# A change to a kernel

A Trainium2 kernel in raw Bass. Each change is traced through the code before it is run; then its result is given, and at the end why.

## The inputs

From the reference program:

~~~python
D_MODEL = 1024
BATCH = 1
SEQ = 128
DEPTH = 2
DEC_BATCH = 1
DEC_SEQ = 512
PAST_LEN = 128
GRID_W = 64
HEAD_DIM = 64
N_HEADS = 8
N_KV_HEADS = 2
GROUP = N_HEADS // N_KV_HEADS
ATTN_W = N_HEADS * HEAD_DIM
KV_W = N_KV_HEADS * HEAD_DIM
WINDOW = 128
BLOCK = 128
HY_W = 512
FILT_EMB = 33
FILT_BANDS = (FILT_EMB - 1) // 2
FILT_HIDDEN = 64
D_FF = 2816
CONV_W = 3
ROPE_BASE = 10000.0
LN_EPS = 1e-5
DEEPNORM_ALPHA = (2 * DEPTH) ** 0.25
DEEPNORM_BETA = (8 * DEPTH) ** -0.25
IN_COLS = ATTN_W + 2 * KV_W + 3 * HY_W + 2 * D_MODEL
SPLITS = [ATTN_W, ATTN_W + KV_W, ATTN_W + 2 * KV_W, ATTN_W + 2 * KV_W + 3 * HY_W,
          ATTN_W + 2 * KV_W + 3 * HY_W + D_MODEL]
kernel_name = 'hybrid_dit_swa_hyena_deepnorm_step'
~~~

The reference program's inputs, by name, type and shape:

~~~text
x_prompt: float32 [1, 128, 1024]
x_sample: float32 [1, 512, 1024]
cache_k: float32 [1, 2, 128, 2, 64]
cache_v: float32 [1, 2, 128, 2, 64]
c: float32 [1, 1024]
c_ctx: float32 [1024]
w_ada: float32 [2, 1024, 6144]
b_ada: float32 [2, 6144]
w_in: float32 [2, 1024, 4352]
attn_sink: float32 [2, 8]
hy_conv_w: float32 [2, 3, 1536]
hy_conv_b: float32 [2, 1536]
filt_w1: float32 [2, 33, 64]
filt_b1: float32 [2, 64]
filt_freq1: float32 [2, 64]
filt_w2: float32 [2, 64, 64]
filt_b2: float32 [2, 64]
filt_freq2: float32 [2, 64]
filt_w3: float32 [2, 64, 1024]
hy_bias: float32 [2, 512]
w_pa: float32 [2, 512, 1024]
w_pb: float32 [2, 512, 1024]
w_out: float32 [2, 1024, 1024]
ln1_g: float32 [2, 1024]
ln1_b: float32 [2, 1024]
w_up: float32 [2, 1024, 5632]
ffn_conv_w: float32 [2, 3, 2816]
ffn_conv_b: float32 [2, 2816]
w_down: float32 [2, 2816, 1024]
ln2_g: float32 [2, 1024]
ln2_b: float32 [2, 1024]
~~~

## The kernel

This version passes the check below. Parts that the changes do not touch are left out, as marked.

~~~python
import math
from contextlib import ExitStack
import numpy as np
import concourse.bass as bass
from concourse import mybir
F32 = mybir.dt.float32
F32R = mybir.dt.float32r
BF16 = mybir.dt.bfloat16
ACT = mybir.ActivationFunctionType
ALU = mybir.AluOpType
P = 128
D_MODEL, DEPTH = 1024, 2
SEQ, DEC_SEQ, PAST = 128, 512, 128
HD, NH, NKV = 64, 8, 2
HY_W, D_FF = 512, 2816
ALPHA = (2 * DEPTH) ** 0.25
LN_EPS = 1e-5
KD = D_MODEL // P
NB = (SEQ + DEC_SEQ) // P
ROW = SEQ + DEC_SEQ + 4
HALF = ROW // 2
C0, L0 = 1, SEQ + 3
CTX, LAT = slice(C0, C0 + SEQ), slice(L0, L0 + DEC_SEQ)
NFF = D_FF // P
# ... lines 25 to 30 stand in the diff
DOWN_W = FH * P
F0_BLOCKS, F1_BLOCKS = 14, 16
GEMM = ([("q", 0), ("q", 1), ("k", 0), ("v", 0)] + [("z", i) for i in range(6)]
        + [("F", 1), ("F", 0), ("I", 0), ("F", 1), ("I", 1)]
        + [x for m in range(KD) for x in (("gate", m), ("proj", m))]
# ... lines 36 to 42 left out
def width(g):
# ... lines 44 to 46 left out
    return CHUNK if kind == "I" else WIDTH[kind]
def stream():
    order = [(0, "ada", s) for s in range(ADA_FIRST)]
    for layer in range(DEPTH):
        for g in range(NG):
            order.append((layer, "g", g))
            if layer == 0:
# ... lines 54 to 75 left out
NT = 2 * (SEQ + DEC_SEQ)
PAIRS = 5
SH1, SC1, G1, SH2, SC2, G2 = (8 * _i for _i in range(6))
KEYS = [[("own", 0, 1)], [("lat", 0, 2), ("ctx", 0, 1)], [("ctx", 0, 1), ("lat", 0, 3)],
        [("ctx", 0, 1), ("lat", 1, 3)], [("ctx", 0, 1), ("lat", 2, 2)]]
MASK_AT = [0, 2, 0, 0, 0]
TWO_PI_PARTS = (6.28125, 0.0019350051879882812, 3.0199159819120541e-07)
MAGIC = 12582912.0
KV_SPACE = 3 * HY_W
EVENTS = dict(
    params_in=16, trig_in=16, w3_in=16, win_in=16 * 4, mod_done=6, w_hi=NG, w_split=NG,
    h_hi=5 * KD, h_ready=4 * KD, hg_ready=KD, x_scaled=2 * KD,
    qkv_mm=10, qkv_out=10, rot_mm=5, rot_out=5, vt_mm=2, vt_out=4,
    z_mm=12, z_raw=12, z_acc=12, z_out=12, xu_ready=4,
    qk_mm=40, qk_out=40, soft_m=5, exp_out=40,
    pt_mm=40, pt_act=20, pt_dve=20, pv_mm=40, osb_out=5, ot_mm=5, at_hi=5, at_lo=5,
    filt_mm=10, filt_out=10, gs_src=10, gs_hi=10, gs_ready=10, gsp_mm=10, gsp_out=10,
# ... lines 93 to 100 left out
CREDIT = dict(w_split=2, down_mm=2, m_ready=1)
# ... lines 102 to 118 left out
class Counts:
    def __init__(self, order):
        self.order = order
        self.layer, self.n = 0, {}
    def start(self, layer):
        self.layer = layer
    def raised(self, event):
        self.n[event] = self.n.get(event, 0) + 1
        return 1
    def slot_of(self, g):
        return (self.layer * NG + g) % 2
    def due(self, event, n):
        return self.layer * EVENTS[event] + CREDIT.get(event, 0) + n
    def prev(self, event, n):
        return (self.layer - 1) * EVENTS[event] + CREDIT.get(event, 0) + n
    def now(self, event):
        return CREDIT.get(event, 0) + self.n[event]
    def end(self):
        for e, n in self.n.items():
            assert e == self.order or n == DEPTH * EVENTS[e], (e, n, EVENTS[e])
# ... lines 139 to 145 stand in the diff
        sem[n] = st.enter_context(nc.semaphore(n))
# ... lines 147 to 153 stand in the diff
    ident = sb("ident", [P, P])
    rot = sb("rot", [P, P])
    ones = sb("ones", [P, P])
    mask = sb("mask", [P, 5 * P], BF16)
    h2T = sb("h2T", [P, NT])
# ... lines 159 to 161 left out
    crow = sb("cond_by_row", [P, 2, D_MODEL])
    with ExitStack() as s:
        trig = sb("trig", [P, 2, DEC_SEQ], F32, s)
    with ExitStack() as s:
        prod = sb("prod", [P, 2, HY_W], F32, s)
    with ExitStack() as s:
        hsrc = sb("h_src_rows", [P, 2, ROW], F32, s)
    with ExitStack() as s:
# ... lines 170 to 172 left out
    with ExitStack() as s:
        rows0 = sb("mod_rows_first", [P, 4 * ADA_GROUP, P], F32, s)
        xin = sb("x_in", [P, NB, D_MODEL], F32, s)
# ... lines 176 to 180 left out
    with ExitStack() as s:
        yout = sb("y_rows", [P, NB, D_MODEL], F32, s)
    with ExitStack() as s:
        vhi = sb("v_hi", [P, 10, HY_W], F32R, s)
        vlo = sb("v_lo", [P, 10, HY_W], F32R, s)
    hhi = sb("h_hi", [P, KD, ROW], F32R)
    hlo = sb("h_lo", [P, KD, ROW], F32R)
    with ExitStack() as s:
        with ExitStack() as s2:
            q = sb("q", [P, 4, ROW], F32, s2)
        ath = sb("attn_hi", [P, 4, ROW], F32R, s)
# ... lines 192 to 197 stand in the diff
        with ExitStack() as s2:
            us = sb("u_spec", [P, 2, HY_W], F32, s2)
            uctx = sb("u_context", [P, HY_W], F32, s2)
        sb("k_v_space", [P, KV_SPACE], F32, s)
        atl = sb("attn_lo", [P, 4, ROW], F32R, s)
        with ExitStack() as s2:
            mlpv = sb("mlp_vec", [P, 4], F32, s2)
            turns2 = sb("sine_turns", [P, HY_W], F32, s2)
        x0c = sb("x0c", [P, NHY, ROW], F32, s)
        xu = sb("xu", [P, NHY, ROW], F32, s)
        with ExitStack() as s2:
# ... lines 209 to 216 stand in the diff
        with ExitStack() as s2:
            hyh = sb("hy_hi", [P, NHY, ROW], F32R, s2)
            hyl = sb("hy_lo", [P, NHY, ROW], F32R, s2)
        with ExitStack() as s2:
            gsp = sb("g_spec", [P, PAIRS, 2, HY_W], F32, s2)
            with ExitStack() as s3:
                filt = sb("filter_blocks", [P, 6, HY_W], F32, s3)
            with ExitStack() as s3:
                ureg = sb("u_blocks", [P, 4, HY_W], F32, s3)
                ufold = sb("u_fold", [P, 4, HY_W], F32, s3)
            yhi = sb("y_hi", [P, 2, 2, HY_W], F32R, s2)
            ylo = sb("y_lo", [P, 2, 2, HY_W], F32R, s2)
    with ExitStack() as s:
        sb("attn_space", [P, 4 * ROW], F32, s)
        with ExitStack() as s2:
            mlb = sb("merged_lo_end", [P, 2, ROW], F32R, s2)
        sb("k_v_space2", [P, KV_SPACE], F32, s)
        with ExitStack() as s2:
            m2_mid = sb("mean_squares", [P, ROW], F32, s2)
# ... lines 236 to 239 left out
    with ExitStack() as s:
        sums = sb("sums", [P, 2, ROW], F32, s)
        sq = sb("squares", [P, 2, ROW], F32, s)
        acth = sb("act_hi", [P, FH, ROW], F32R, s)
# ... lines 244 to 251 stand in the diff
        return mla[:, d, :] if d < KD - 2 else mlb[:, d - KD + 2, :]
    gp = st.enter_context(nc.psum_tensor("gemm_psum", [P, 4, 512], F32))
    ax = st.enter_context(nc.psum_tensor("aux_psum", [P, 4, 512], F32))
    def y_banks(b):
# ... lines 256 to 299 left out
    STREAM = stream()
    STEP = {item: n for n, item in enumerate(STREAM)}
# ... lines 302 to 312 left out
    def _(sp):
        lane = Counts(None)
        due = lane.due
        sp.dma_start(cs[:, :, :], A["cond"]).then_inc(sem["cond_in"], 16)
        for n, (L, what, i) in enumerate(STREAM):
            lane.start(L)
            if n == 2:
                sp.dma_start(ident[:, :], A["ident"]).then_inc(sem["x_in"], 16)
                sp.dma_start(xin[:, 0, :], A["x_prompt"][0]).then_inc(sem["x_in"], 16)
                sp.dma_start(xin[:, 1:NB, :], A["x_sample"][0].rearrange("(b p) d -> p b d", p=P))\
                    .then_inc(sem["x_in"], 16)
# ... lines 324 to 331 stand in the diff
                    sp.wait_ge(sem["ada_t"], 4 * (ADA_LATER.index((before[0], before[2])) + 1))
                else:
                    sp.wait_ge(sem["w_split"], NG * before[0] + CREDIT["w_split"] + before[2] + 1)
            if what == "ada":
                src, w = A["ada"][i] if L == 0 and i < ADA_FIRST else A["ada_t"][L, i], CHUNK
            elif GEMM[i][0] in "FI":
# ... lines 338 to 344 stand in the diff
            dst = A["y_prompt"][0] if b == 0 else A["y_sample"][0, P * (b - 1):P * b, :]
            sp.dma_start(dst, yout[:, b, :]).then_inc(sem["y_dma"], 16)
        sp.wait_ge(sem["y_dma"], 16 * NB)
    @block.tensor
    def _(pe):
# ... lines 350 to 359 stand in the diff
        for t in range(4):
            if t >= 2:
                pe.wait_ge(sem["row_first"], t - 1)
            ada(t)
        pe.wait_ge(sem["x_in"], 16 * 3)
# ... lines 365 to 373 left out
        for n, (a, b) in enumerate(cols):
# ... lines 375 to 377 left out
            for t in range(4 + 2 * n, 6 + 2 * n):
                pe.wait_ge(sem["row_first"], t - 1)
                ada(t)
        for t in range(10, 4 * ADA_GROUP):
            pe.wait_ge(sem["row_first"], t - 1)
            ada(t)
        for t in range(4 * ADA_GROUP):
            pe.wait_ge(sem["row_first"], t + 1)
            tr(ax[:, 3, 2 * t:2 * t + 2], rows0[0:2, t, :], ident[0:2, 0:2]).then_inc(sem["col_mm"], 1)
# ... lines 387 to 389 left out
        lane = Counts(None)
        due, raised, now, slot_of = lane.due, lane.raised, lane.now, lane.slot_of
        def tile(g, c, blocks, off, moving, event, ready=None):
# ... lines 393 to 397 left out
            for kk in range(blocks):
                if ready:
                    ready(kk)
                for n, (w, lo) in enumerate(((whi[s], False), (whi[s], True), (wlo[s], False))):
# ... lines 402 to 407 left out
        def tile_half(g, c, blocks, off, moving, event, hf, ready=None):
            t, s = TILES.index((g, c)), slot_of(g)
            for kk in range(blocks):
                if ready:
                    ready(kk)
                for n, (w, lo) in enumerate(((whi[s], False), (whi[s], True), (wlo[s], False))):
# ... lines 414 to 417 left out
        def tile_both(g, c, blocks, off, moving, event, ready=None):
# ... lines 419 to 423 left out
            for kk in range(blocks):
                if ready:
                    ready(kk)
                for n, (w, lo) in enumerate(((whi[s], False), (whi[s], True), (wlo[s], False))):
# ... lines 428 to 433 left out
        def opening(g0, event, banks, free, base, between):
            for hf in range(2):
                for p_ in range(2):
                    g = g0 + p_
                    s = slot_of(g)
                    if hf == 0:
                        pe.wait_ge(sem["w_split"], due("w_split", g + 1))
                    free(hf, p_)
                    for kk in range(KD):
                        if p_ == 0:
                            pe.wait_ge(sem["h_ready"], due("h_ready", base + KD * hf + kk + 1))
                        for c in range(2):
                            for n, (w, lo) in enumerate(((whi[s], False), (whi[s], True), (wlo[s], False))):
# ... lines 447 to 453 left out
        def both(g, moving, event, ready, each=False):
# ... lines 455 to 457 left out
            for kk in range(KD):
                ready(kk)
                for c in range(2):
                    for n, (w, lo) in enumerate(((whi[s], False), (whi[s], True), (wlo[s], False))):
# ... lines 462 to 469 left out
        def h_gemm(g, tiles, event, fresh=False):
            pe.wait_ge(sem["w_split"], due("w_split", g + 1))
# ... lines 472 to 476 left out
        def qk(b, n0, n1):
            for n in range(n0, n1):
# ... lines 479 to 486 left out
                for kd, f, m in KEYS[b]:
                    rhs = {"own": lambda: k[pr, 0, CTX], "ctx": lambda: kcT[pr, :],
# ... lines 489 to 523 left out
        def spectrum(pair_, places, bank, event):
            s = slot_of(gF + 1) if pair_ < 3 else slot_of(gF if event == "gsp_mm" else gF + 3)
            nk = len(places)
            for o in range(2):
# ... lines 528 to 530 left out
                for kb, pl in enumerate(places):
                    blk = (4 * pair_ + 2 * o + kb) if pair_ < 3 else (8 * (pair_ - 3) + 4 * o + kb)
                    cols_ = slice(P * blk, P * (blk + 1))
                    for n, (w, v) in enumerate(((whi, vhi), (whi, vlo), (wlo, vhi))):
# ... lines 535 to 537 left out
        def inverse(pair_, slot, first, final):
            ys = Y_SLOT[pair_]
            pe.wait_ge(sem["y_ready"], due("y_ready", 2 * pair_ + 2))
            for j in range(NHY):
                for o in range(2):
                    at = 512 * (2 * ((pair_ - 1) % 2) + o)
                    for n, (y, w) in enumerate(((yhi, whi), (yhi, wlo), (ylo, whi))):
# ... lines 545 to 559 left out
        for L in range(DEPTH):
            lane.start(L)
            def q_free(hf, p_):
                if hf:
                    pe.wait_ge(sem["qkv_out"], due("qkv_out", 2 * p_ + 2))
                elif L:
                    for m in (KD - 2, KD - 1):
                        pe.wait_ge(sem["down_out"], lane.prev("down_out", down_i(1, m, p_)))
            def q_between(kk):
                if L and kk == 3:
                    ln_stats(1, 1, lane.prev)
# ... lines 571 to 574 left out
            for r in range(5):
# ... lines 576 to 579 left out
                src = q[:, r, LAT] if r < 4 else k[:, 0, LAT]
                mm(ax[:, r % 4, :], rot[:, :], src, start=True, stop=True).then_inc(sem["rot_mm"], raised("rot_mm"))
# ... lines 582 to 590 left out
            pe.wait_ge(sem["vt_out"], due("vt_out", 4))
# ... lines 592 to 609 left out
            for n in range(10):
# ... lines 611 to 613 left out
                mm(ax[:, n % 4, :], h2T[:, at:at + P], w3[:, HY_W * (n % 2):HY_W * (n % 2 + 1)],
                           start=True, stop=True).then_inc(sem["filt_mm"], raised("filt_mm"))
            pe.wait_ge(sem["filt_out"], due("filt_out", 10))
            pe.wait_ge(sem["w_split"], due("w_split", gF + 1))
            pe.wait_ge(sem["gs_ready"], due("gs_ready", 6))
            for p_ in GSP_PAIRS:
# ... lines 620 to 622 left out
                if p_ == 0:
                    pe.wait_ge(sem["w_split"], due("w_split", gF + 2))
# ... lines 625 to 634 left out
            for j in range(NHY):
                for o in range(2):
                    cols_ = slice(P * (12 + o), P * (13 + o))
                    for n, (y, w) in enumerate(((yhi, whi), (yhi, wlo), (ylo, whi))):
# ... lines 639 to 642 left out
            pe.wait_ge(sem["w_split"], due("w_split", gF + 3))
            inverse(1, slot_of(gF + 2), True, False)
            pe.wait_ge(sem["w_split"], due("w_split", gF + 4))
# ... lines 646 to 648 left out
            pe.wait_ge(sem["w_split"], due("w_split", gF + 5))
            inverse(3, slot_of(gF + 4), False, False)
            inverse(4, slot_of(gF + 4), False, True)
            for m in range(KD):
# ... lines 653 to 656 left out
                pe.wait_ge(sem["w_split"], due("w_split", g + 2))
# ... lines 658 to 663 left out
            for i in range(2):
                g = at_g("out", i)
                pe.wait_ge(sem["w_split"], due("w_split", g + 1))
# ... lines 667 to 670 left out
            for hf in range(2):
                for m in range(4, KD):
                    g = at_g("out", m // 2)
                    if hf == 0:
                        pe.wait_ge(sem["w_split"], due("w_split", g + 1))
# ... lines 676 to 689 left out
            for hf in range(2):
# ... lines 691 to 698 left out
                for m in range(KD - 2 if hf else KD):
                    g = at_g("down", KD * hf + m)
                    pe.wait_ge(sem["w_split"], due("w_split", g + 1))
                    tile_both(g, 0, FH, 0, a_mov, "down_mm", a_in if m == 0 else None)
            for hf in range(2):
                for m in range(KD - 2, KD):
                    g = at_g("down", KD + m)
                    if hf == 0:
                        pe.wait_ge(sem["w_split"], due("w_split", g + 1))
# ... lines 708 to 713 left out
        lane.end()
# ... lines 715 to 723 left out
    def _(act):
        lane = Counts("act_order")
        due, raised, now, slot_of = lane.due, lane.raised, lane.now, lane.slot_of
        run = nc.scalar.activation
        act.wait_ge(sem["cond_in"], 16)
        run(cs[:, :, :], cs[:, :, :], ACT.Silu).then_inc(sem["cond_ready"], 1)
        def first_rows(a, b):
            for t in range(a, b):
                act.wait_ge(sem["ada_mm"], t + 1)
                run(rows0[0:2, t, :], gp[0:2, t % 2, ADA_AT:ADA_AT + P], ACT.Copy).then_inc(sem["row_first"], 1)
        def sine(i):
# ... lines 735 to 737 left out
            run(dst[:, a:b], dst[:, a:b], ACT.Sin).then_inc(sem["mlp_sin"], 1)
        first_rows(0, 6)
        for i in range(3):
            first_rows(6 + 2 * i, 8 + 2 * i)
            sine(i)
        first_rows(12, 16)
        def split(g):
# ... lines 745 to 757 stand in the diff
        def soft(b):
            nk = len(key_blocks[b]) * P
            act.wait_ge(sem["soft_m"], due("soft_m", b + 1))
            run(small[:, 32:40], small[:, 24:32], ACT.Exp).then_inc(sem["act_order"], raised("act_order"))
            for n in range(NH):
                run(sc[:, n, 0:nk], sc[:, n, 0:nk], ACT.Exp, bias=small[:, 16 + n:17 + n],
                       scale=HD ** -0.5, accum_out=small[:, 40 + n:41 + n]).then_inc(sem["exp_out"], raised("exp_out"))
        def tpv(b):
            nk = len(key_blocks[b]) * P
            for n in range(0, NH, 2):
# ... lines 768 to 770 left out
                run(pt[:, 0, 0:nk], ax[:, 0, 0:nk], ACT.Copy).then_inc(sem["pt_act"], raised("pt_act"))
            act.wait_ge(sem["ot_mm"], due("ot_mm", b + 1))
            run(ath[:, :, tok(b)], ax[:, 3, :].rearrange("p (j t) -> p j t", j=4), ACT.Copy).then_inc(sem["at_hi"], raised("at_hi"))
        def square(w, m, h=None):
# ... lines 775 to 780 left out
            run(dst, x[:, m, cols_], ACT.Square).then_inc(sem["sq_out"], raised("sq_out"))
        def mean_square(w, h):
            act.wait_ge(sem["mean_mm"], due("mean_mm", 2 * w + h + 1))
            run((m2_mid, m2_last)[w][:, half(h)], ax[:, h, 0:HALF], ACT.Square, scale=1 / D_MODEL)\
                .then_inc(sem["mean_sq"], raised("mean_sq"))
        def root_rows(w, h):
            act.wait_ge(sem["ln_var"], due("ln_var", 2 * w + h + 1))
            r = ax[:, 2 + h, 0:HALF]
            run(r, r, ACT.Sqrt).then_inc(sem["ln_sqrt"], raised("ln_sqrt"))
        def h_make(base, h, d, sh, sc_):
            if d >= 2:
                act.wait_ge(sem["h_ready"], due("h_ready", base + KD * h + d - 1))
            for gr, a, b in groups(h):
                run(hsrc[:, d % 2, a:b], x[:, d, a:b], ACT.Identity, bias=mod[:, sh + d, gr:gr + 1],
                    scale=mod[:, sc_ + d, gr:gr + 1]).then_inc(sem["act_order"], raised("act_order"))
            act.wait_ge(sem["act_order"], now("act_order"))
            run(hhi[:, d, half(h)], hsrc[:, d % 2, half(h)], ACT.Copy).then_inc(sem["h_hi"], raised("h_hi"))
        def up_gate(jj, src, raw_to, acc_to):
            run(raw_to, src, ACT.Copy).then_inc(sem["up_raw"], raised("up_raw"))
            run(acc_to, src, ACT.Identity, bias=parc("ff_b", jj), scale=parc("ff_w", 3 * jj + 1))\
# ... lines 801 to 804 left out
        def up_finish(jj):
            sl = jj % 2
            act.wait_ge(sem["up_taps"], due("up_taps", jj + 1))
            run(ga[:, sl, :], ga[:, sl, :], ACT.Gelu).then_inc(sem["up_gelu"], raised("up_gelu"))
# ... lines 809 to 811 left out
        def q_half(t, h):
            act.wait_ge(sem["qkv_mm"], due("qkv_mm", 4 * h + t + 1))
            run(q[:, t, half(h)], gp[:, 2 * (t % 2) + t // 2, 0:HALF], ACT.Copy).then_inc(sem["qkv_out"], raised("qkv_out"))
        for L in range(DEPTH):
            lane.start(L)
# ... lines 817 to 844 left out
            for t in range(4, 6):
                act.wait_ge(sem["qkv_mm"], due("qkv_mm", t + 5))
                dst = k[:, 0, :] if t == 4 else vrow
                run(two(dst), pair(t), ACT.Copy).then_inc(sem["qkv_out"], raised("qkv_out"))
            if L == 0:
                sine(5)
                act.wait_ge(sem["cond_rows_in"], 16)
                run(crow[:, :, :], crow[:, :, :], ACT.Silu).then_inc(sem["cond_rows"], 1)
            for i in range(6):
                split(5 + i)
                for c in range(2):
# ... lines 856 to 861 left out
                    src = pair(t)
                    run(two(zt[:, c, :]), src, ACT.Copy).then_inc(sem["z_raw"], raised("z_raw"))
                    dst = ca[:, c, :] if i < 4 else x0c[:, 2 * (i - 4) + c, :]
                    zi = (4 + i, 8 + i)[c] if i < 4 else 2 * (i - 4) + c
                    run(two(dst), src, ACT.Identity, bias=parc("hy_b", zi),
                           scale=parc("hy_w", 3 * zi + 1)).then_inc(sem["z_acc"], raised("z_acc"))
                if i == 0:
                    act.wait_ge(sem["vt_mm"], due("vt_mm", 1))
                    run(vtok[:, 1:NB, :], ax[:, 1, :].rearrange("p (b t) -> p b t", t=P), ACT.Copy).then_inc(sem["vt_out"], raised("vt_out"))
                    act.wait_ge(sem["vt_mm"], due("vt_mm", 2))
                    run(vtok[:, 0, :], ax[:, 2, 0:P], ACT.Copy).then_inc(sem["vt_out"], raised("vt_out"))
                    run(kcT[:, :], ax[:, 2, P:2 * P], ACT.Copy).then_inc(sem["vt_out"], raised("vt_out"))
                    run(kout[:, :], ax[:, 2, 2 * P:3 * P], ACT.Copy).then_inc(sem["vt_out"], raised("vt_out"))
# ... lines 875 to 883 left out
            for b in range(NB):
                act.wait_ge(sem["ut_mm"], due("ut_mm", b + 1))
                run(ureg[:, b - 1, :] if b else uctx[:, :], gp[:, b % 4, :], ACT.Copy).then_inc(sem["ut_out"], raised("ut_out"))
            def u_hi(a, b):
                for n in range(a, b):
                    src = ureg[:, n, :] if n < 4 else uctx[:, :] if n == 4 else ufold[:, n - 5, :]
                    hi(vhi[:, US_V[n], :], src, *(("ut_out", 5) if n < 5 else ("us_src", n - 4)), "us_hi")
            for r in range(10):
                act.wait_ge(sem["gsp_mm"], due("gsp_mm", r + 1))
                run(gsp[:, GSP_PAIRS[r // 2], r % 2, :], ax[:, r % 4, :], ACT.Copy).then_inc(sem["gsp_out"], raised("gsp_out"))
# ... lines 894 to 898 left out
            for p_ in range(PAIRS):
                for o in range(2):
# ... lines 901 to 904 left out
                    run(us[:, o, :], gp[:, r % 4, :], ACT.Copy).then_inc(sem["usp_out"], raised("usp_out"))
# ... lines 906 to 918 left out
            for d in range(KD):
                if d >= 2:
                    act.wait_ge(sem["hg_ready"], due("hg_ready", d - 1))
                for gr, cols_ in enumerate((CTX, LAT)):
                    run(hsrc[:, d % 2, cols_], x[:, d, cols_], ACT.Identity, bias=mod[:, SH1 + d, gr:gr + 1],
                        scale=mod[:, SC1 + d, gr:gr + 1]).then_inc(sem["act_order"], raised("act_order"))
                act.wait_ge(sem["act_order"], now("act_order"))
                run(hhi[:, d, :], hsrc[:, d % 2, :], ACT.Copy).then_inc(sem["h_hi"], raised("h_hi"))
            split(gF + 6)
            for m in range(KD):
# ... lines 929 to 931 left out
                for c in range(2):
# ... lines 933 to 935 left out
                    run(two(gates[:, c, :]), pair(t), ACT.Sigmoid).then_inc(sem["gate_out"], raised("gate_out"))
# ... lines 937 to 1000 left out
            if L + 1 < DEPTH:
                act.wait_ge(sem["ada_t"], 4 * len(ADA_LATER))
            mean_square(1, 0)
            root_rows(1, 0)
            if L + 1 < DEPTH:
                act.wait_ge(sem["mod_next"], L + 1)
                act.wait_ge(sem["pads_h"], due("pads_h", 4))
                for d in range(KD):
                    act.wait_ge(sem["ln_norm"], due("ln_norm", 2 * KD + d + 1))
                    h_make(H_NEXT, 0, d, SH1, SC1)
                    if d == 1:
                        square(1, KD - 2, 1)
                        lane.start(L + 1)
                        split(0)
                        lane.start(L)
                    if d == 5:
                        square(1, KD - 1, 1)
                lane.start(L + 1)
                split(1)
                lane.start(L)
                mean_square(1, 1)
                root_rows(1, 1)
                for d in range(KD):
                    act.wait_ge(sem["ln_norm"], due("ln_norm", 3 * KD + d + 1))
                    h_make(H_NEXT, 1, d, SH1, SC1)
                    if d == 2 or d == KD - 1:
                        lane.start(L + 1)
                        for t in ((0, 1) if d == 2 else (2, 3)):
                            q_half(t, 0)
                        lane.start(L)
            else:
                for h in range(2):
# ... lines 1033 to 1035 left out
                    for d in range(KD):
                        act.wait_ge(sem["ln_norm"], due("ln_norm", (2 + h) * KD + d + 1))
                        run(x[:, d, half(h)], x[:, d, half(h)], ACT.Identity, bias=parc("ln2_b", d),
# ... lines 1039 to 1041 left out
        lane.end()
        for b in range(NB):
            act.wait_ge(sem["y_mm"], b + 1)
            run(yout[:, b, 512:1024], y_banks(b)[:, 1, :], ACT.Copy).then_inc(sem["y_out_act"], 1)
    @block.vector
    def _(dve):
        lane = Counts("dve_order")
        due, raised, now, slot_of = lane.due, lane.raised, lane.now, lane.slot_of
        V = nc.vector
        TT, TS, STT = V.tensor_tensor, V.tensor_scalar, V.scalar_tensor_tensor
        for n in ("w_split", "m_ready"):
# ... lines 1053 to 1081 left out
        n_ord[0] += 2
        b_ada = lambda v: par[:, PAR["b_ada"] + KD * v:PAR["b_ada"] + KD * (v + 1)]
        def modulation(v, sums_, bias):
            STT(mod[:, KD * v:KD * (v + 1), :], sums_.rearrange("p (j g) -> p j g", g=2),
                float(v in (1, 4)), bias.unsqueeze(2).to_broadcast([P, KD, 2]), ALU.add, ALU.add).then_inc(sem["mod_done"], raised("mod_done"))
# ... lines 1087 to 1093 stand in the diff
                        dve.wait_ge(sem["ada_t"], k_ - 1)
                    k_ += 1
# ... lines 1096 to 1102 stand in the diff
                    dve.wait_ge(sem["ada_t"], k_)
                    modulation(t // KD, mod[:, t + 1 - KD:t + 1, :].rearrange("p j g -> p (j g)"), b_ada(t // KD))
# ... lines 1105 to 1111 stand in the diff
        def h_lo_row(d):
            lo(hlo[:, d, :], hsrc[:, d % 2, :], hhi[:, d, :], "h_hi", 2 * KD + d + 1, "hg_ready")
        def over_norm(v, g, b, event, by):
            tmp = small[:, 48:64].rearrange("p (j g) -> p j g", g=2)
            wide = lambda ap: ap.unsqueeze(2).to_broadcast([P, KD, 2])
            sh, sc_ = mod[:, KD * v:KD * (v + 1), :], mod[:, KD * (v + 1):KD * (v + 2), :]
            TT(tmp, sc_, wide(b), ALU.mult).then_inc(sem["dve_order"], raised("dve_order"))
            dve.wait_ge(sem["dve_order"], now("dve_order"))
            TT(sh, sh, tmp, ALU.add).then_inc(sem["dve_order"], raised("dve_order"))
            TT(sc_, sc_, wide(g), ALU.mult).then_inc(sem[event], by)
# ... lines 1122 to 1128 left out
        def conv(i):
            dve.wait_ge(sem["z_acc"], due("z_acc", 2 * i + 2))
            if i < 4:
# ... lines 1132 to 1134 left out
                TT(xu[:, i, :], ca[:, 0, :], ca[:, 1, :], ALU.mult).then_inc(sem["xu_ready"], raised("xu_ready"))
# ... lines 1136 to 1139 left out
        def rope(r):
# ... lines 1141 to 1144 left out
            TT(row, row, trig[:, 0, :], ALU.mult).then_inc(sem["dve_order"], raised("dve_order"))
            TT(tmp, ax[:, r % 4, :], trig[:, 1, :], ALU.mult).then_inc(sem["dve_order"], raised("dve_order"))
            dve.wait_ge(sem["dve_order"], now("dve_order"))
            TT(row, row, tmp, ALU.add).then_inc(sem["rot_out"], raised("rot_out"))
# ... lines 1149 to 1156 left out
        def soft(b):
# ... lines 1158 to 1169 left out
            TT(small[:, 24:32], sink, small[:, 8:16], ALU.subtract).then_inc(sem["soft_m"], raised("soft_m"))
        def tpv(b):
            nk = len(key_blocks[b]) * P
            dve.wait_ge(sem["exp_out"], due("exp_out", NH * (b + 1)))
            TT(small[:, 48:56], small[:, 40:48], small[:, 32:40], ALU.add).then_inc(sem["dve_order"], raised("dve_order"))
# ... lines 1175 to 1194 left out
            TT(osb[:, :].rearrange("p (n d) -> p n d", d=HD),
# ... lines 1196 to 1200 left out
            TT(atl[:, :, tok(b)], ax[:, 3, :].rearrange("p (j t) -> p j t", j=4),
                  f32(ath[:, :, tok(b)]), ALU.subtract).then_inc(sem["at_lo"], raised("at_lo"))
# ... lines 1203 to 1217 left out
        def sum2(w, m, h=None):
# ... lines 1219 to 1222 left out
            if m == 1:
                STT(sums[:, 1, cols_], sums[:, 1, cols_], LN_EPS * D_MODEL / P, sq[:, 1, cols_], ALU.add, ALU.add)\
                    .then_inc(sem["sum2_out"], raised("sum2_out"))
            else:
                TT(sums[:, 1, cols_], sums[:, 1, cols_], sq[:, m % 2, cols_], ALU.add).then_inc(sem["sum2_out"], raised("sum2_out"))
        def ln_rstd(w, h):
# ... lines 1229 to 1231 left out
            STT(r, r, 1 / D_MODEL, (m2_mid, m2_last)[w][:, half(h)], ALU.mult, ALU.subtract)\
# ... lines 1233 to 1239 left out
        def centre(w, h, d):
            STT(x[:, d, half(h)], ax[:, h, 0:HALF], -1 / D_MODEL, x[:, d, half(h)], ALU.mult, ALU.add)\
                .then_inc(sem["ln_mid"], raised("ln_mid"))
        def ln_mul(w, h, d):
# ... lines 1244 to 1246 left out
            TT(x[:, d, half(h)], x[:, d, half(h)], ax[:, 2 + h, 0:HALF], ALU.mult).then_inc(sem["ln_norm"], raised("ln_norm"))
# ... lines 1248 to 1253 left out
        def up_mul(jj):
# ... lines 1255 to 1257 left out
            if jj < 2:
                TT(ga[:, sl, half(0)], ga[:, sl, half(0)], gp[:, 2 + jj, 0:HALF], ALU.mult).then_inc(sem["dve_order"], raised("dve_order"))
                TT(ga[:, sl, half(1)], ga[:, sl, half(1)], ax[:, 2 * jj, 0:HALF], ALU.mult).then_inc(sem["up_out"], raised("up_out"))
            else:
                TT(two(ga[:, sl, :]), two(ga[:, sl, :]), pair(TILES.index((at_g("up", jj), 1))), ALU.mult)\
                    .then_inc(sem["up_out"], raised("up_out"))
            lo(actl[:, jj % FH, :], ga[:, sl, :], acth[:, jj % FH, :], "act_hi", jj + 1, "act_ready")
        for L in range(DEPTH):
            lane.start(L)
            dve.wait_ge(sem["params_in"], due("params_in", 16))
            if L == 0:
                dve.wait_ge(sem["col_mm"], 4 * ADA_GROUP)
# ... lines 1270 to 1297 left out
            for n in range(10):
                dve.wait_ge(sem["filt_mm"], due("filt_mm", n + 1))
                dve.wait_ge(sem["win_in"], due("win_in", 16 * (1 if n < 4 else n // 2)))
                TT(prod[:, n % 2, :], ax[:, n % 4, :], filt[:, 2 + n % 4, :], ALU.mult).then_inc(sem["filt_out"], raised("filt_out"))
# ... lines 1302 to 1306 left out
                TT(ssum[b], prod[:, 0, :], prod[:, 1, :], ALU.add).then_inc(sem[event], raised(event))
                TT(dreg[:, :], prod[:, 0, :], prod[:, 1, :], ALU.subtract).then_inc(sem["gs_src"], raised("gs_src"))
# ... lines 1309 to 1314 left out
            for n in range(4):
                a, b, op = ((0, 2, ALU.add), (1, 3, ALU.add), (0, 2, ALU.subtract), (1, 3, ALU.subtract))[n]
                TT(prod[:, n % 2, :], ssum[a], ssum[b], op).then_inc(sem["gs_src"], raised("gs_src"))
# ... lines 1318 to 1320 left out
            for n in range(4):
                a, b, op = ((0, 2, ALU.add), (1, 3, ALU.add), (0, 2, ALU.subtract), (1, 3, ALU.subtract))[n]
                TT(ufold[:, n, :], ureg[:, a, :], ureg[:, b, :], op).then_inc(sem["us_src"], raised("us_src"))
            for n in range(9):
                if n == 4:
                    split(gF + 2)
                src = ureg[:, n, :] if n < 4 else uctx[:, :] if n == 4 else ufold[:, n - 5, :]
                if n == 5:
                    dve.wait_ge(sem["us_src"], now("us_src"))
                lo(vlo[:, US_V[n], :], src, vhi[:, US_V[n], :], "us_hi", n + 1, "us_ready")
            for p_ in range(PAIRS):
# ... lines 1332 to 1334 left out
                TT(prod[:, 0, :], us[:, 0, :], gr, ALU.mult).then_inc(sem["dve_order"], raised("dve_order"))
                TT(prod[:, 1, :], us[:, 1, :], gi, ALU.mult).then_inc(sem["dve_order"], raised("dve_order"))
                dve.wait_ge(sem["dve_order"], now("dve_order"))
                TT(us[:, 0, :], us[:, 0, :], gi, ALU.mult).then_inc(sem["dve_order"], raised("dve_order"))
                TT(us[:, 1, :], us[:, 1, :], gr, ALU.mult).then_inc(sem["dve_order"], raised("dve_order"))
                dve.wait_ge(sem["dve_order"], now("dve_order"))
                real = p_ < 2
                TT(us[:, 0, :], us[:, 0, :], us[:, 1, :], ALU.add).then_inc(sem["dve_order" if real else "y_src"], raised("dve_order" if real else "y_src"))
# ... lines 1343 to 1346 left out
                TT(us[:, 1, :], prod[:, 0, :], prod[:, 1, :], ALU.subtract).then_inc(sem["dve_order" if real else "y_src"], raised("dve_order" if real else "y_src"))
# ... lines 1348 to 1353 left out
                if p_ == 1:
# ... lines 1355 to 1359 left out
                    TT(xu[:, :, CTX], xu[:, :, CTX], x0c[:, :, CTX], ALU.mult).then_inc(sem["dve_order"], raised("dve_order"))
# ... lines 1361 to 1364 left out
            for d in range(KD):
# ... lines 1366 to 1371 left out
                if d >= KD - NHY:
                    j = d - KD + NHY
                    dve.wait_ge(sem["dve_order"], now("dve_order"))
                    TT(xu[:, j, LAT], xu[:, j, LAT], x0c[:, j, LAT], ALU.mult).then_inc(sem["hy_src"], raised("hy_src"))
# ... lines 1376 to 1378 left out
            for m in range(KD):
# ... lines 1380 to 1382 left out
                if L == 0:
                    if m == 0:
                        dve.wait_ge(sem["cond_rows"], 1)
                    for to, c in ADA_SLOTS[g]:
                        ada_t(to, c)
                split(g + 2)
                for c in range(2):
                    dve.wait_ge(sem["gate_out"], due("gate_out", 2 * m + c + 1))
                    dve.wait_ge(sem["proj_mm"], due("proj_mm", 2 * m + c + 1))
                    TT(two(gates[:, c, :]), two(gates[:, c, :]), pair(TILES.index((g + 1, c))), ALU.mult).then_inc(sem["proj_out"], raised("proj_out"))
                dve.wait_ge(sem["proj_out"], now("proj_out"))
                TT(gates[:, 0, :], gates[:, 0, :], gates[:, 1, :], ALU.add).then_inc(sem["m_src"], raised("m_src"))
# ... lines 1395 to 1437 left out
            for hf in range(2):
                for j in range(0 if hf else 2, FH):
# ... lines 1440 to 1445 left out
                    if L == 0:
                        for to, c in ADA_SLOTS[g]:
                            ada_t(to, c)
                if hf == 0:
                    dve.wait_ge(sem["mod_done"], now("mod_done"))
                for m in range(KD - 2 * hf):
# ... lines 1452 to 1458 left out
                    if L == 0:
                        for to, c in ADA_SLOTS.get(g, []):
                            ada_t(to, c)
                    if hf and m == 1 and L + 1 < DEPTH:
                        dve.wait_ge(sem["b_next_in"], 16 * (L + 1))
                        dve.wait_ge(sem["ada_t"], 4 * len(ADA_LATER))
# ... lines 1465 to 1478 left out
            for d in range(KD):
# ... lines 1480 to 1482 left out
                if d == 2 and following:
                    lane.start(L + 1)
                    split(0)
                    lane.start(L)
# ... lines 1487 to 1490 left out
            if following:
                lane.start(L + 1)
                split(1)
                lane.start(L)
# ... lines 1495 to 1497 left out
        lane.end()
# ... lines 1499 to 1502 left out
    def _(pool):
        lane = Counts("pool_order")
        due, raised, now, slot_of = lane.due, lane.raised, lane.now, lane.slot_of
# ... lines 1506 to 1512 left out
                    G.memset(b[:, :, a:e], 0.0).then_inc(sem[event if n == 0 else "pool_order"], raised(event if n == 0 else "pool_order"))
# ... lines 1514 to 1519 left out
        def h_lo(base, h, d):
            n = base + KD * h + d + 1
            pool.wait_ge(sem["h_hi"], due("h_hi", n + KD if base else n))
            G.tensor_tensor(hlo[:, d, half(h)], hsrc[:, d % 2, half(h)], f32(hhi[:, d, half(h)]), ALU.subtract)\
# ... lines 1524 to 1532 left out
        for L in range(DEPTH):
            lane.start(L)
# ... lines 1535 to 1547 left out
            pool.wait_ge(sem["vt_out"], due("vt_out", 4))
            pool.dma_start(A["out_k"][L], kout[:, :]).then_inc(sem["kv_dma"], 16)
# ... lines 1550 to 1605 left out
        lane.end()
# ... lines 1607 to 1616 left out
    kk = np.arange(SEQ // 2)
# ... lines 1618 to 1649 left out
def _shape_constants():
# ... lines 1651 to 1668 left out
    def times(L):
# ... lines 1670 to 1674 left out
        rates = np.abs(np.linspace(math.log(1e-2) / 1.5, math.log(1e-2) / 0.3, HY_W, dtype=np.float32))
# ... lines 1676 to 1688 left out
def _layouts(i):
# ... lines 1690 to 1692 left out
        d, kk, n = w.shape
# ... lines 1694 to 1698 left out
    qw = qw.reshape(D, D_MODEL, NH, HD)[:, :, heads].reshape(D, D_MODEL, 512)
    out["w_q"] = chunks(qw, 2)
    out["w_k"], out["w_v"] = chunks(rest[..., 0:P], 1), chunks(rest[..., P:2 * P], 1)
    z = rest[..., 2 * P:2 * P + 3 * HY_W].reshape(D, D_MODEL, 12, P)
    order = [t for n in range(4) for t in (4 + n, 8 + n)] + [0, 1, 2, 3]
    out["w_z"] = chunks(z[:, :, order].reshape(D, D_MODEL, 12 * P), 2)
    ga = rest[..., 2 * P + 3 * HY_W:].reshape(D, D_MODEL, 2, KD, P)
    out["w_gate"] = chunks(ga.transpose(0, 1, 3, 2, 4).reshape(D, D_MODEL, 16 * P), 2)
    pa = np.asarray(i["w_pa"]).reshape(D, NH, HD, D_MODEL)[:, heads].reshape(D, 512, D_MODEL)
    out["w_proj"] = chunks(np.concatenate([pa, np.asarray(i["w_pb"])], axis=1), 1)
    out["w_out"] = chunks(np.asarray(i["w_out"]), 2)
    up = np.asarray(i["w_up"]).reshape(D, D_MODEL, 2, NFF, P).transpose(0, 1, 3, 2, 4)
    out["w_up"] = chunks(up.reshape(D, D_MODEL, 2 * D_FF), 2)
    down = np.asarray(i["w_down"]).reshape(D, 2, D_FF // 2, D_MODEL)
    out["w_down"] = np.ascontiguousarray(np.concatenate([chunks(down[:, 0], 1), chunks(down[:, 1], 1)], axis=1))
    w_ada = np.asarray(i["w_ada"])
    out["ada"] = chunks(w_ada[:1, :, :2 * D_MODEL], 2)[0]
    w_t = w_ada.transpose(0, 2, 1).reshape(D, ADA_STEPS, 2, P, D_MODEL)
    out["ada_t"] = np.ascontiguousarray(w_t.transpose(0, 1, 3, 2, 4)).reshape(D, ADA_STEPS, P, CHUNK)
# ... lines 1718 to 1727 left out
    out["cond_rows"] = np.ascontiguousarray(np.broadcast_to(c2.T, (P, 2, D_MODEL)))
# ... lines 1729 to 1732 left out
    w3 = np.zeros((D, P, 2 * HY_W), np.float32)
# ... lines 1734 to 1736 left out
    out["w2"], out["w3"] = w2, w3
    out["mlpv"] = np.ascontiguousarray(np.stack(
        [np.asarray(i[n]).reshape(-1) for n in ("filt_b1", "filt_freq1", "filt_b2", "filt_freq2")], axis=1))
    out["x_prompt"], out["x_sample"] = np.asarray(i["x_prompt"]), np.asarray(i["x_sample"])
    return out
# ... lines 1742 to 1748 stand in the diff
    outs = {"y_prompt": (1, SEQ, D_MODEL), "y_sample": (1, DEC_SEQ, D_MODEL),
            "out_k": (DEPTH, SEQ, NKV * HD), "out_v": (DEPTH, SEQ, NKV * HD)}
    for n, s in outs.items():
        A[n] = nc.dram_tensor("res_" + n, s, F32, kind="ExternalOutput").ap()
    _program(nc, A)
# ... lines 1754 to 1756 left out
~~~

## The check

Each version is built for the chip and then run in the instruction-level simulator with its race detector on. The run must end, and the outputs must be finite and agree with the reference within bounds. A version can fail by a data race, a semaphore race, a deadlock, NaN or inf, wrong values, a read of memory that it has not written, or a refusal by the build. The simulator fills memory that was never written with NaN and refuses most reads of bytes that still belong to an earlier tile.

## Change 1, to the kernel above

~~~diff
--- before.py
+++ after.py
@@ -25,6 +25,7 @@
 FH = NFF // 2
 NHY = HY_W // P
 CHUNK = 2048
+RAWS = 3
 ADA_STEPS = 6 * D_MODEL // 256
 ADA_FIRST = 2 * D_MODEL // 256
 ADA_GROUP = D_MODEL // 256
@@ -139,7 +140,7 @@
 def _program(nc, A):
     st = ExitStack()
     sem = {n: st.enter_context(nc.semaphore(n)) for n in EVENTS}
-    for n in ("raw0", "raw1", "ada_mm", "row_first", "col_mm", "ada_t",
+    for n in ("raw0", "raw1", "raw2", "ada_mm", "row_first", "col_mm", "ada_t",
               "cond_rows_in", "cond_rows", "b_next_in", "cond_in", "x_in", "consts_in", "x_zero",
               "cond_ready", "mod_next", "aff_ffn", "aff_next", "x_norm", "x_tr", "x_row", "mlp_mm", "mlp_arg", "mlp_sin", "mlp_order", "mask_done",
               "y_mm", "y_out", "y_out_act", "y_dma"):
@@ -147,7 +148,7 @@
     def sb(name, shape, dt=F32, where=st):
         return where.enter_context(nc.sbuf_tensor(name, shape, dt))
     x = sb("x", [P, KD, ROW])
-    raw = [sb(f"w_raw{i}", [P, CHUNK]) for i in range(2)]
+    raw = [sb(f"w_raw{i}", [P, CHUNK]) for i in range(RAWS)]
     whi = [sb(f"w_hi{i}", [P, CHUNK], F32R) for i in range(2)]
     wlo = [sb(f"w_lo{i}", [P, CHUNK], F32R) for i in range(2)]
     par = sb("par", [P, -(-NPAR // 16) * 16])
@@ -192,6 +193,8 @@
         with ExitStack() as s2:
             k = sb("k", [P, 1, ROW], F32, s2)
             vtok = sb("v_tok", [P, NB, P], F32, s2)
+            kcT = sb("kcT", [P, P], F32, s2)
+            kout = sb("k_out", [P, P], F32, s2)
         with ExitStack() as s2:
             send = sb("filter_sums_end", [P, 2, HY_W], F32, s2)
             dreg = sb("d_block", [P, HY_W], F32, s2)
@@ -209,8 +212,6 @@
             sc = sb("scores", [P, NH, 4 * P], F32, s2)
             pt = sb("p_t", [P, 2, 4 * P], F32, s2)
             osb = sb("o_sb", [P, 4 * P], F32, s2)
-            kcT = sb("kcT", [P, P], F32, s2)
-            kout = sb("k_out", [P, P], F32, s2)
             zt = sb("z_rows", [P, 2, ROW], F32, s2)
             ca = sb("z_acc", [P, 2, ROW], F32, s2)
             w3 = sb("w3", [P, 2 * HY_W], F32, s2)
@@ -244,8 +245,6 @@
         actl = sb("act_lo", [P, FH, ROW], F32R, s)
         gz = sb("gate_rows", [P, 2, ROW], F32, s)
         ga = sb("gate_acc", [P, 2, ROW], F32, s)
-        with ExitStack() as s2:
-            sb("cond_space", [P, 2, D_MODEL], F32, s2)
         m2_last = sb("mean_squares_end", [P, ROW], F32, s)
     ssum = [filt[:, 0, :], filt[:, 1, :], send[:, 0, :], send[:, 1, :]]
     def mlo(d):
@@ -324,8 +323,8 @@
                 for dst, src in ((feat, "feat"), (w1, "w1"), (w2, "w2"), (mlpv, "mlpv"), (rot, "rot"),
                                  (ones, "ones"), (mask_in, "mask")):
                     sp.dma_start(dst[:, :], A[src]).then_inc(sem["consts_in"], 16)
-            if n >= 2:
-                before = STREAM[n - 2]
+            if n >= RAWS:
+                before = STREAM[n - RAWS]
                 if before[1] == "ada" and before[0] == 0 and before[2] < ADA_FIRST:
                     sp.wait_ge(sem["ada_mm"], 2 * (before[2] + 1))
                 elif before[1] == "ada":
@@ -338,7 +337,7 @@
                 src, w = A["".join(map(str, GEMM[i]))], width(i)
             else:
                 src, w = A["w_" + GEMM[i][0]][L, GEMM[i][1]], width(i)
-            sp.dma_start(raw[n % 2][:, 0:w], src).then_inc(sem[f"raw{n % 2}"], 16)
+            sp.dma_start(raw[n % RAWS][:, 0:w], src).then_inc(sem[f"raw{n % RAWS}"], 16)
         for b in range(NB):
             sp.wait_ge(sem["y_out"], b + 1)
             sp.wait_ge(sem["y_out_act"], b + 1)
@@ -350,10 +349,10 @@
         pe.sem_inc(sem["down_mm"], CREDIT["down_mm"])
         def ada(t):
             n = STEP[(0, "ada", t // 2)]
-            pe.wait_ge(sem[f"raw{n % 2}"], 16 * (n // 2 + 1))
+            pe.wait_ge(sem[f"raw{n % RAWS}"], 16 * (n // RAWS + 1))
             for kk in range(KD):
                 last = mm(gp[0:2, t % 2, ADA_AT:ADA_AT + P], cs[:, kk, :],
-                          raw[n % 2][:, P * (KD * (t % 2) + kk):P * (KD * (t % 2) + kk + 1)],
+                          raw[n % RAWS][:, P * (KD * (t % 2) + kk):P * (KD * (t % 2) + kk + 1)],
                           start=kk == 0, stop=kk == KD - 1)
             last.then_inc(sem["ada_mm"], 1)
         pe.wait_ge(sem["cond_ready"], 1)
@@ -745,13 +744,13 @@
             s = slot_of(g)
             n = width(g)
             st_ = STEP[(lane.layer, "g", g)]
-            act.wait_ge(sem[f"raw{st_ % 2}"], 16 * (st_ // 2 + 1))
+            act.wait_ge(sem[f"raw{st_ % RAWS}"], 16 * (st_ // RAWS + 1))
             if g >= 2:
                 ev, m = chunk_done[g - 2]
                 act.wait_ge(sem[ev], due(ev, m))
             else:
                 act.wait_ge(sem["down_mm"], due("down_mm", g - 1))
-            run(whi[s][:, 0:n], raw[st_ % 2][:, 0:n], ACT.Copy).then_inc(sem["w_hi"], raised("w_hi"))
+            run(whi[s][:, 0:n], raw[st_ % RAWS][:, 0:n], ACT.Copy).then_inc(sem["w_hi"], raised("w_hi"))
         def hi(dst, src, ready, n, event):
             act.wait_ge(sem[ready], due(ready, n))
             run(dst, src, ACT.Copy).then_inc(sem[event], raised(event))
@@ -1087,7 +1086,7 @@
         def ada_t(to, c):
             n = STEP[(to, "ada", c)]
             k_ = 4 * ADA_LATER.index((to, c))
-            dve.wait_ge(sem[f"raw{n % 2}"], 16 * (n // 2 + 1))
+            dve.wait_ge(sem[f"raw{n % RAWS}"], 16 * (n // RAWS + 1))
             for t in (2 * c, 2 * c + 1):
                 for gr in range(2):
                     if k_ >= 2:
@@ -1096,7 +1095,7 @@
                     late = to and t >= G2
                     dst = small[:, 2 * (t - G2) + gr:2 * (t - G2) + gr + 1] if late else mod[:, t, gr:gr + 1]
                     V.tensor_tensor_reduce(out=ax[:, 2 * gr:2 * gr + 2, :].rearrange("p a b -> p (a b)"),
-                                           in0=raw[n % 2][:, D_MODEL * (t % 2):D_MODEL * (t % 2 + 1)],
+                                           in0=raw[n % RAWS][:, D_MODEL * (t % 2):D_MODEL * (t % 2 + 1)],
                                            in1=crow[:, gr, :], scale=1.0, scalar=0.0, op0=ALU.mult,
                                            op1=ALU.add, accum_out=dst).then_inc(sem["ada_t"], 1)
                 if t % KD == KD - 1 and to == 0:
@@ -1105,7 +1104,7 @@
         def split(g):
             s, n = slot_of(g), width(g)
             dve.wait_ge(sem["w_hi"], due("w_hi", g + 1))
-            TT(wlo[s][:, 0:n], raw[STEP[(lane.layer, "g", g)] % 2][:, 0:n], f32(whi[s][:, 0:n]), ALU.subtract).then_inc(sem["w_split"], raised("w_split"))
+            TT(wlo[s][:, 0:n], raw[STEP[(lane.layer, "g", g)] % RAWS][:, 0:n], f32(whi[s][:, 0:n]), ALU.subtract).then_inc(sem["w_split"], raised("w_split"))
         def lo(dst, src, hi_, event_hi, n, event):
             dve.wait_ge(sem[event_hi], due(event_hi, n))
             TT(dst, src, f32(hi_), ALU.subtract).then_inc(sem[event], raised(event))
@@ -1742,7 +1741,7 @@
 def kernel(**inputs):
     import concourse.bacc as bacc
     from concourse.bass_utils import run_bass_kernel_spmd
-    nc = bacc.Bacc("TRN2", target_bir_lowering=False, num_devices=1, dynamic_dma_scratch_size=4096)
+    nc = bacc.Bacc("TRN2", target_bir_lowering=False, num_devices=1, dynamic_dma_scratch_size=1024)
     arrays = {**_layouts(inputs), **_shape_constants()}
     A = {n: nc.dram_tensor("in_" + n, a.shape, mybir.dt.from_np(a.dtype), kind="ExternalInput").ap()
          for n, a in arrays.items()}
~~~

### Trace

1. The diff, in order.
- `RAWS = 3`.
- Semaphore `raw2` is added.
- `raw` gets a third [P, 2048] F32 buffer.
- `kcT` and `kout` move into the ExitStack of `k` and `vtok`. They leave the one of `sc`, `pt`, `osb`, `zt`, `ca`, `w3`.
- `cond_space` is removed ahead of `m2_last`.
- The SP prefetch wait looks back `RAWS` steps, and its DMA uses slot and semaphore `n % RAWS`.
- `ada` on PE, `split` on ACT, and `ada_t` and `split` on DVE use the new slot and count.
- `dynamic_dma_scratch_size` goes from 4096 to 1024.

2. Ring, first trips. n = 0, 1, 2 go to raw0, raw1, raw2 with no wait, and each semaphore reaches 16. n = 3 has `before = STREAM[0]`, an early ada, so SP waits `ada_mm` 2. PE's `ada(0)` and `ada(1)` both read step 0 and raise it to 2. They waited raw0 >= 16*(0//3+1) = 16. DMA 3 then overwrites raw0, and its consumer waits 16*(3//3+1) = 32. `ADA_FIRST` = 8, so n = 7 is slot 1 with a wait of 16*3 = 48, and n = 1, 4, 7 are exactly three DMAs. The numbers agree.

3. Ring, middle. The item after the eight early ada items is (0, g, 0) at n = 8, slot 2, wait 48 on raw2, met by n = 2, 5, 8. SP at n = 8 waits for the reader of step 5: `ada_mm` 2*(5+1) = 12. At n = 11 it waits for step 8: `w_split` NG*0 + 2 + 0 + 1 = 3. DVE's `split` reads `raw[STEP % RAWS]` and raises `w_split` after ACT's `w_hi`, so both readers of the slot are done. A later ada item is released by `ada_t` 4*(index+1), raised by the four reductions that read the slot. All three kinds of reader use the same modulus.

4. Can two DMAs on one raw semaphore be in flight, mixing their partial counts? DMA n is issued only after the reader of n-3 finished, and that reader first waited for the full count of n-3. So each semaphore has one DMA outstanding at a time. The Trainium skill's DMA page asks for one semaphore per slot in flight, and `raw0..raw2` give that. The last trip has the same form. Looking back three steps instead of two only lets SP run earlier, so no new cycle appears.

5. Does SP reach its side loads earlier? The x loads at `n == 2` now follow two unblocked DMAs. In the old code no wait preceded their issue either, since the `n >= 2` test comes later in the loop. The constants' loads stand under the same `n == 2`, so the same holds for them.

6. Space. `raw` adds 8192 bytes per partition. The scratch gives back 3072 if counted per partition. The feed-forward region drops from 77280 + 8192 to 77280 + 2576. The attention scope loses 1024 from its inner part. Unseen allocations (lines 159-161, 170-180, 236-239) prevent forming the total, so the fit is not decided here. What a 1024 scratch means for the Pool queue's descriptors is not stated in the Trainium skill beyond a carveout overflow being possible.

7. The moved buffers, in bytes. ROW = 128 + 512 + 4 = 644, so `k` is 2576. `vtok` is 5*128*4 = 2560. `kcT` is 512 and `kout` is 512. The group runs from S to S + 2576 + 2560 + 512 + 512 = S + 6160, without any padding. The group closes, `send` + `dreg` (4096 + 2048 = 6144) and `us` + `uctx` (6144) reuse it, and then `sb("k_v_space", [P, KV_SPACE], F32, s)` reserves it. `KV_SPACE = 3 * HY_W` = 1536 floats = 6144 bytes. The old group took 5136 and fitted. The new one is 16 bytes longer than the reservation, and alignment padding could only lengthen it.

8. What lies there? The next allocation is `atl = sb("attn_lo", [P, 4, ROW], F32R, s)`, from S + 6144. `kout` spans S + 5648 to S + 6160. So `kout[:, 124:128]` shares its bytes with `atl[:, 0, 0:4]` on every partition. With padding the overlap is wider.

9. Who touches those bytes? ACT writes `run(kout[:, :], ax[:, 2, 2 * P:3 * P], ACT.Copy)` at i == 0 of the z loop. Pool then waits `vt_out` 4 and issues `pool.dma_start(A["out_k"][L], kout[:, :]).then_inc(sem["kv_dma"], 16)`. DVE writes `atl[:, :, tok(b)]` in `tpv(b)`. For the prompt block tok is CTX, columns 1 to 128, so columns 1, 2 and 3 of row 0 fall on `kout` columns 125 to 127.

10. Is that DVE write ordered after the DMA's read? Its visible preconditions are `exp_out`, the attention chain and `ot_mm`/`at_hi`, which reach back to `vt_out`. They order it after ACT's copy into `kout`, not after the DMA. A wait on `kv_dma` would cover the read. No printed line ahead of `tpv` has one. The old layout had no reason for one there: `kout` lay inside the `sc` scope, at about byte 23040, where `filt[:, 1]` is the later occupant, and `vtok` was reused only by `send`. Both of those are filter-phase writes after attention. Some lines of `soft` and `tpv` are left out, so an incidental wait cannot be excluded, but nothing printed supplies it.

11. Other effects of the overlap. `atl` column 0 is a pad. Pads are zeroed by Pool memsets whose targets are left out. If `atl` is among them, that memset meets ACT's `kout` write and the DMA read on the same bytes, with an unordered pair or a nonzero pad possible. This adds to the hazard.

12. The other aliases of the new place. `kcT` (S + 5136 to S + 5648) and most of `kout` lie under `dreg` and `uctx`. `kcT` is read by `qk`, which ends before `pv`, and `k` and `vtok` already needed that order. `dreg` over `kout` needs the DMA's read of `kout` ordered before the first `gs_src` subtraction, for which a wait on `kv_dma` serves. The old code needed such an order too; the line is left out.

13. Weighing. The ring arithmetic closes. The overlap of `kout` and `atl` is certain from the printed sizes, and the pair of DMA read and DVE write carries no visible order, which a race detector would report even if timing keeps the values right. A refusal for space ranks second because its total is unseen, and a hidden early wait on `kv_dma` would be the way to a pass. The forecast is a data race on the last bytes of `kout` against `atl`.

Verdict before the run: it fails with a data race (chance of passing: 21 in 100).

### Result

The version failed with a data race.

~~~text
RaceCondition: Single-core race (core 0)
WRITE(k_out) without proper synchronization with prior op WRITE(attn_lo) which is Pool instruction #32, but this WRITE is only synchronized with Pool instructions through #26.
Prior Instruction I-19667 :  PL Memset out=[dt.float32@attn_lo_set:[[2576, 128], [644, 4]]] mode=Const constant=0  update:S[pool_order]++1
Current Instruction I-14437 : ACT Activation out=[dt.float32@k_out_set:[[128, 128], [1, 128]]] in=[dt.float32@aux_psum_set+1280:[[2048, 128], [1, 128]], 0, 1, 0] func=ActivationFunctionType.Copy  update:S[vt_out]++1
~~~

## Trying a fix

Step 11, on the overlap of steps 7 and 8: Pool memset #32 zeroes the `attn_lo` pads, and the ACT copy into `k_out` is ordered only through Pool #26. The line moving `kout` is the fault; without it the group takes 5648 of 6144 bytes, without padding.

~~~diff
--- before.py
+++ after.py
@@ -195,5 +195,4 @@
             vtok = sb("v_tok", [P, NB, P], F32, s2)
             kcT = sb("kcT", [P, P], F32, s2)
-            kout = sb("k_out", [P, P], F32, s2)
         with ExitStack() as s2:
             send = sb("filter_sums_end", [P, 2, HY_W], F32, s2)
@@ -213,4 +212,5 @@
             pt = sb("p_t", [P, 2, 4 * P], F32, s2)
             osb = sb("o_sb", [P, 4 * P], F32, s2)
+            kout = sb("k_out", [P, P], F32, s2)
             zt = sb("z_rows", [P, 2, ROW], F32, s2)
             ca = sb("z_acc", [P, 2, ROW], F32, s2)
~~~

`kout` now occupies bytes 22528 to 23040 of the inner scope, still under `filt[:, 1]`, and cannot meet `atl`. That branch grows to 37440 bytes, below the 53248 of its sibling with `gsp`, so the scope's peak is unchanged. `zt`, `ca` and `w3` stand 512 bytes below their original places; a left-out DMA or memset could meet them there, or the third raw buffer could expose an order this race hid. A pass is likelier. Chance of passing: 76 in 100.

The patched version passed the check.

The pass confirms that moving `kout` out of the group, with `kcT` left there, removes the race; the patched version was not run on a chip. It is a cure and adds no wait. It gives up half of the change's buffer move and keeps the third raw buffer and the smaller scratch. The forecast's DMA or memset meeting `zt`, `ca` or `w3` was a guess at left-out lines, and no such fault was reported.

Two statements of the try are wrong. The line that moves `kout` is not a fault by itself: `kcT` and `kout` are 512 bytes each, either one alone leaves the group at 5648 bytes without padding, and only the two together pass 6144. The sibling with `gsp` does not reach 53248 bytes either. Its `filt`, its `ureg` with `ufold`, and its `yhi` with `ylo` start at the same byte in turn, so it peaks at 20480 + 16384 = 36864. The branch of `sc` therefore sets the peak of the sibling scopes, at 37440 bytes: 512 more than in change 1, and 512 less than in the kernel before it.

## Why change 1 failed

The deciding rule is the message's: two writes to the same bytes need an order. In the kernel before the change, `kout` lay in the `sc` scope, away from `atl`, so this pair needed none.

A chip would be exposed too. The Trainium skill's architecture page says engines run unsynchronized and that concurrent access to the same memory is a real hazard. A late memset could zero a key value bound for `out_k`, and an early one leaves key data in the pad (not run).

The trace in hindsight. Steps 7 and 8 decided it. Step 11 named the reported pair conditionally, because the memset targets were left out. Steps 9, 10 and 13 put first the DMA read against the DVE write, a pair no run shows and which rested on left-out lines of `soft` and `tpv`.

Step 10 is false in "`vtok` was reused only by `send`". Without padding `vtok` spans 2576 to 5136 of its group, so `dreg` (4096 to 6144), `us` (0 to 4096) and `uctx` (4096 to 6144) reuse it too.

The patched version has neither overlap pair. Its pass settles, for the simulator, the space doubt of step 6, the ring, and `kcT` under `dreg` and `uctx` from step 12. It does not settle the `kv_dma` order before `dreg`, since `kout` no longer lies there.

To carry over. When buffers move into a scope whose space is held afterwards by a fixed-size reservation, add up the scope in bytes against that reservation. If the scope is longer, list every access to the allocations that it reaches, pad memsets included, and find the order of each against the moved buffers.
